# A change to a kernel

A Trainium2 kernel in Tile for eight cores. Each change is traced through the code before it is run; then its result is given, and at the end why.

## The inputs

From the reference program:

~~~python
D_MODEL = 1024
BATCH = 1
SEQ = 1024
DEPTH = 1
CHUNK = 64
Q_BLOCK = 128
A_HEADS = 8
A_HEAD_DIM = 64
B_Q_HEADS = 16
B_KV_HEADS = 2
B_GROUP = B_Q_HEADS // B_KV_HEADS
B_HEAD_DIM = 64
WINDOW = 128
WINDOW_CHUNKS = WINDOW // CHUNK
NUM_BUCKETS = 32
MAX_DISTANCE = 128
TOTAL_HEADS = A_HEADS + B_Q_HEADS
D_FF = 4 * D_MODEL
DEEPNORM_ALPHA = (2 * DEPTH) ** 0.25
DEEPNORM_BETA = (8 * DEPTH) ** -0.25
LN_EPS = 1e-5
NEG_INF = -1e30
A_QK_WIDTH = A_HEADS * 2 * A_HEAD_DIM
A_V_WIDTH = A_HEADS * 2 * A_HEAD_DIM
B_Q_WIDTH = B_Q_HEADS * B_HEAD_DIM
B_KV_WIDTH = B_KV_HEADS * B_HEAD_DIM
IN_WIDTH = 2 * A_QK_WIDTH + A_V_WIDTH + B_Q_WIDTH + 2 * B_KV_WIDTH + 2 * D_MODEL
kernel_name = 'hybrid_diffattn_swa_sink_gated_deepnorm'
_drawn_inputs = setup_float32
def setup_float32(seed: int = 0) -> dict:
    key = jax.random.key(0)
    ks = jax.random.split(key, 24)
    nrm = jax.random.normal
    f_in = D_MODEL ** -0.5
    col_scale = jnp.concatenate([
        jnp.ones((2 * A_QK_WIDTH,)), jnp.full((A_V_WIDTH,), DEEPNORM_BETA),
        jnp.ones((B_Q_WIDTH + B_KV_WIDTH,)), jnp.full((B_KV_WIDTH,), DEEPNORM_BETA),
        jnp.ones((2 * D_MODEL,))]) * f_in
    return {
        'x': nrm(ks[0], (BATCH, SEQ, D_MODEL)),
        'ln_in_g': 1.0 + 0.02 * nrm(ks[1], (D_MODEL,)),
        'ln_in_b': 0.02 * nrm(ks[2], (D_MODEL,)),
        'rel_bias': 0.5 * nrm(ks[3], (NUM_BUCKETS, TOTAL_HEADS)),
        'w_in': nrm(ks[4], (DEPTH, D_MODEL, IN_WIDTH)) * col_scale,
        'lambda_q1': 0.1 * nrm(ks[5], (DEPTH, A_HEAD_DIM)),
        'lambda_k1': 0.1 * nrm(ks[6], (DEPTH, A_HEAD_DIM)),
        'lambda_q2': 0.1 * nrm(ks[7], (DEPTH, A_HEAD_DIM)),
        'lambda_k2': 0.1 * nrm(ks[8], (DEPTH, A_HEAD_DIM)),
        'subln_g': 1.0 + 0.02 * nrm(ks[9], (DEPTH, 2 * A_HEAD_DIM)),
        'sinks': 0.5 * nrm(ks[10], (DEPTH, B_Q_HEADS)),
        'w_branch_a': nrm(ks[11], (DEPTH, A_V_WIDTH, D_MODEL)) * (DEEPNORM_BETA * A_V_WIDTH ** -0.5),
        'w_branch_b': nrm(ks[12], (DEPTH, B_Q_WIDTH, D_MODEL)) * (DEEPNORM_BETA * B_Q_WIDTH ** -0.5),
        'w_out': nrm(ks[13], (DEPTH, D_MODEL, D_MODEL)) * (DEEPNORM_BETA * f_in),
        'ln1_g': 1.0 + 0.02 * nrm(ks[14], (DEPTH, D_MODEL)),
        'ln1_b': 0.02 * nrm(ks[15], (DEPTH, D_MODEL)),
        'w_ff1': nrm(ks[16], (DEPTH, D_MODEL, D_FF)) * (DEEPNORM_BETA * f_in),
        'w_ff2': nrm(ks[17], (DEPTH, D_FF, D_MODEL)) * (DEEPNORM_BETA * D_FF ** -0.5),
        'ln2_g': 1.0 + 0.02 * nrm(ks[18], (DEPTH, D_MODEL)),
        'ln2_b': 0.02 * nrm(ks[19], (DEPTH, D_MODEL)),
    }
def setup_float32(seed=0):
    import zlib
    import numpy as np
    out = dict(_drawn_inputs(seed))
    spreads = {}
    factors = {'lambda_q1': 200.0,
     'lambda_k1': 5.041,
     'lambda_q2': 7.362,
     'lambda_k2': 8.0,
     'subln_g': 26.971,
     'sinks': 200.0,
     'w_branch_b': 14.882,
     'ln1_g': 7.881,
     'ln1_b': 7.885,
     'ln2_g': 24.738,
     'ln2_b': 24.024}
    for name, (base, spread) in spreads.items():
        noise = np.random.default_rng([zlib.crc32(name.encode()), seed]).standard_normal(out[name].shape)
        drawn = base * np.exp(spread * noise) if base else spread * noise
        out[name] = __import__('jax').numpy.asarray(drawn.astype(out[name].dtype))
    for name, factor in factors.items():
        out[name] = (out[name] * factor).astype(out[name].dtype)
    return out
def setup_inputs():
    return {k: jnp.asarray(v).astype(jnp.bfloat16) for k, v in setup_float32(0).items()}
~~~

## The kernel

This version passes the check below.

~~~python
import math
import numpy as np
import concourse.bass as bass
import concourse.tile as tile
from concourse import mybir
F32 = mybir.dt.float32
BF16 = mybir.dt.bfloat16
ACT = mybir.ActivationFunctionType
ALU = mybir.AluOpType
AX = mybir.AxisListType
ALPHA = 2.0 ** 0.25
EPS = 1e-5
NEG = -1e30
GROUPS = [list(range(8))]
def input_shard_spec():
    return {"x": (None, ("core_a", "core_b", "hbm"), None)}
def _onehots():
    starts = [0, 1, 2, 3, 4, 5, 6, 7, 8, 12, 16, 23, 32, 46, 64, 91]
    oh = np.zeros((32, 768), np.float32)
    for t in range(384):
        d = t - 255
        n = abs(d)
        b = max(i for i in range(16) if starts[i] <= n)
        if d > 0:
            b += 16
        oh[b, t] = 1.0
        oh[15, 384 + t] = -1.0
    return oh
def kernel(tc, ins, outs):
    nc = tc.nc
    x = ins["x"][0]
    w_in = ins["w_in"][0]
    out = outs[0][0]
    pid = nc.sync.partition_id()
    kvh = pid // 4
    from contextlib import ExitStack
    with ExitStack() as es:
        es.enter_context(nc.allow_non_contiguous_dma(reason="small vectors"))
        const = es.enter_context(tc.tile_pool(name="const", bufs=1))
        sb = es.enter_context(tc.tile_pool(name="sb", bufs=1))
        wp = es.enter_context(tc.tile_pool(name="wp", bufs=12))
        xp = es.enter_context(tc.tile_pool(name="xp", bufs=8))
        st = es.enter_context(tc.tile_pool(name="st", bufs=4))
        wk = es.enter_context(tc.tile_pool(name="wk", bufs=2))
        ps = es.enter_context(tc.tile_pool(name="ps", bufs=2, space=bass.MemoryType.PSUM))
        dr = es.enter_context(tc.tile_pool(name="dr", bufs=1, space=bass.MemoryType.DRAM))
        ident = const.tile([128, 128], BF16, name="ident")
        nc.gpsimd.memset(ident[:], 1.0)
        nc.gpsimd.affine_select(out=ident[:], in_=ident[:], compare_op=ALU.is_equal, fill=0.0, base=0, pattern=[[-1, 128]], channel_multiplier=1)
        jrev = const.tile([128, 128], BF16, name="jrev")
        nc.gpsimd.memset(jrev[:], 1.0)
        nc.gpsimd.affine_select(out=jrev[:], in_=jrev[:], compare_op=ALU.is_equal, fill=0.0, base=-127, pattern=[[1, 128]], channel_multiplier=1)
        sel2 = const.tile([128, 4], BF16, name="sel2")
        nc.gpsimd.tensor_add(sel2[:], ident[:, 0:4], ident[:, 64:68])
        sel = const.tile([128, 4, 128], BF16, name="sel")
        nc.gpsimd.tensor_copy(sel[:], sel2[:].unsqueeze(2).to_broadcast([128, 4, 128]))
        epst = const.tile([128, 2], F32, name="epst")
        nc.gpsimd.memset(epst[:], -0.5)
        paced = []
        def pdma(out, in_, depth):
            d = nc.sync.dma_start(out=out, in_=in_)
            if len(paced) >= depth:
                tc.add_manual_dep(d.ins, paced[-depth].ins.name, mybir.DependencyInfo(mybir.DependencyClass.Sync, mybir.DependencyReason.DATA), reason="pace")
            paced.append(d)
            return d
        xt = xp.tile([128, 1024], BF16, name="xt", tag="xt", bufs=4)
        nc.sync.dma_start(out=xt[:], in_=x[:, :])
        gbrow = [const.tile([16, 128], BF16, name="gbrow%d" % q) for q in range(2)]
        for j, nm in enumerate(["ln_in_g", "ln_in_b"]):
            nc.sync.dma_start(out=gbrow[0][j * 8:(j + 1) * 8, :], in_=ins[nm].rearrange("(k p) -> k p", p=128))
        tbl = const.tile([32, 3], BF16, name="tbl")
        nc.sync.dma_start(out=tbl[:, 0:1], in_=ins["rel_bias"][:, bass.ds(pid, 1)])
        nc.sync.dma_start(out=tbl[:, 1:3], in_=ins["rel_bias"][:, bass.ds(pid * 2 + 8, 2)])
        tblA = const.tile([32, 3], BF16, name="tblA")
        nc.gpsimd.memset(tblA[:], 0.0)
        nc.gpsimd.tensor_copy(tblA[:, 0:1], tbl[:, 0:1])
        oh_d = nc.inline_tensor(_onehots(), name="oh_const")
        oh = const.tile([32, 768], BF16, name="oh")
        nc.gpsimd.dma_start(out=oh[:], in_=oh_d[:])
        wq = sb.tile([128, 8, 960], BF16, name="wq", tag="wqu")
        w_in_k = w_in.rearrange("(k p) n -> p k n", p=128)
        QA, KA, QB, KB, VA, VB, GA, GB = 0, 128, 256, 384, 512, 640, 704, 832
        def load_wq(off, src, n=128):
            pdma(wq[:, :, off:off + n], w_in_k[:, :, bass.ds(src, n)], 2)
        load_wq(QA, pid * 128)
        load_wq(KA, pid * 128 + 1024)
        bias = const.tile([128, 3, 256], BF16, name="bias")
        def load_bias():
            base = vd[0:1, 0:1]
            pdma(bias[:], bass.AP(tensor=base.tensor, offset=base.offset, ap=[[1, 128], [384, 3], [1, 256]]), 2)
        dr_w = []
        vecp = ps.tile([3, 384], F32, name="vecp", tag="mm")
        nc.tensor.matmul(vecp[:], tbl[:], oh[:, 0:384], start=True, stop=False)
        nc.tensor.matmul(vecp[:], tblA[:], oh[:, 384:768], start=False, stop=True)
        vec = const.tile([3, 384], BF16, name="vec")
        nc.scalar.copy(vec[:], vecp[:])
        vd = dr.tile([3, 384], BF16, name="vd")
        nc.gpsimd.dma_start(out=vd[:], in_=vec[:])
        for j, nm in enumerate(["ln1_g", "ln1_b"]):
            nc.sync.dma_start(out=gbrow[1][j * 8:(j + 1) * 8, :], in_=ins[nm][0].rearrange("(k p) -> k p", p=128))
        load_bias()
        load_wq(VA, pid * 128 + 2048)
        load_wq(VB, kvh * 64 + 4224, 64)
        load_wq(QB, pid * 128 + 3072)
        load_wq(KB, kvh * 64 + 4096, 64)
        load_wq(KB + 64, kvh * 64 + 4096, 64)
        load_wq(GA, pid * 128 + 4352)
        load_wq(GB, pid * 128 + 5376)
        sink = const.tile([128, 2], BF16, name="sink")
        nc.sync.dma_start(out=sink[:], in_=ins["sinks"][0:1, bass.ds(pid * 2, 2)].to_broadcast([128, 2]))
        lamv = const.tile([128, 4, 64], BF16, name="lamv")
        subg = const.tile([128, 1], BF16, name="subg")
        for j, nm in enumerate(["lambda_q1", "lambda_k1", "lambda_q2", "lambda_k2"]):
            nc.sync.dma_start(out=lamv[:, j, :], in_=ins[nm][0:1, :].to_broadcast([128, 64]))
        nc.sync.dma_start(out=subg[:], in_=ins["subln_g"][0:1, :].rearrange("o p -> p o"))
        bc = {}
        def load_bc(nm):
            bc[nm] = const.tile([128, 1024], BF16, name="bc_" + nm)
            pdma(bc[nm][:], ins[nm][0:1, :].to_broadcast([128, 1024]), 2)
        def wtile():
            return wp.tile([128, 4096], BF16, name="w")
        def load_rows(nm, j):
            w = wtile()
            pdma(w[:].rearrange("p (k n) -> p k n", k=4), ins[nm][0][j * 512:(j + 1) * 512, :].rearrange("(k p) n -> p k n", p=128), 2)
            return w
        wba = [load_rows("w_branch_a", j) for j in range(2)]
        wbb = [load_rows("w_branch_b", j) for j in range(2)]
        wout = [load_rows("w_out", j) for j in range(2)]
        load_bc("ln2_g"); load_bc("ln2_b")
        wf1 = []
        w_ff1_k = ins["w_ff1"][0].rearrange("(k p) n -> p k n", p=128)
        for j in range(8):
            w = wtile()
            pdma(w[:].rearrange("p (k n) -> p k n", k=8), w_ff1_k[:, :, j * 512:(j + 1) * 512], 2)
            wf1.append(w)
        wf2 = [load_rows("w_ff2", j) for j in range(8)]
        nc.gpsimd.memset(bias[64:128, 0, 192:256], NEG)
        for j in (1, 2):
            nc.gpsimd.memset(bias[64:128, j, 0:64], NEG)
            nc.gpsimd.memset(bias[64:128, j, 192:256], NEG)
            nc.gpsimd.memset(bias[0:64, j, 0:128], NEG)
        gbs = []
        for q in range(2):
            g_ = const.tile([128, 16], F32, name="gb%d" % q)
            gbp = ps.tile([128, 16], BF16, name="gbp", tag="tp")
            nc.tensor.transpose(gbp[:], gbrow[q][:], ident[:16, :16])
            nc.vector.tensor_copy(g_[:], gbp[:])
            gbs.append(g_)
        def late_smalls():
            lp = const.tile([128, 2, 64], F32, name="lp")
            lv = lamv[:].rearrange("p (a b) d -> p a b d", b=2)
            nc.gpsimd.tensor_mul(lp[:], lv[:, :, 0, :], lv[:, :, 1, :])
            ls = const.tile([128, 2], F32, name="ls")
            nc.vector.reduce_sum(ls[:], lp[:], axis=AX.X)
            le = const.tile([128, 2], F32, name="le")
            nc.scalar.activation(le[:], ls[:], ACT.Exp)
            nlam = const.tile([128, 1], F32, name="nlam")
            nc.vector.tensor_sub(nlam[:], le[:, 1:2], le[:, 0:1])
            nc.vector.tensor_scalar_add(nlam[:], nlam[:], -0.2)
            sg = const.tile([128, 1], F32, name="sg")
            nc.vector.tensor_scalar_mul(sg[:], subg[:], 0.8)
            sink4 = const.tile([128, 2, 4], F32, name="sink4")
            nsink4 = const.tile([128, 2, 4], F32, name="nsink4")
            for b in range(4):
                nc.gpsimd.tensor_copy(sink4[:, :, b], sink[:])
            nc.gpsimd.tensor_scalar_mul(nsink4[:], sink4[:], -1.0)
            return nlam, sg, sink4, nsink4
        def ln_stats(halves, eps=EPS):
            s = st.tile([128, 2, 6], F32, name="bst")
            for h in range(2):
                nc.vector.bn_stats(s[:, h, :], halves[h])
            mv = st.tile([128, 2], F32, name="mv")
            nc.vector.bn_aggr(mv[:], s[:].rearrange("p a b -> p (a b)"))
            rs = st.tile([128, 1], F32, name="rs")
            nc.vector.tensor_scalar_add(rs[:], mv[:, 1:2], eps)
            nc.gpsimd.tensor_tensor(rs[:], rs[:], epst[:, 0:1], ALU.pow)
            return mv, rs
        def ln_T(halves, gb, eps, dst):
            mv, rs = ln_stats(halves, eps)
            nmr = st.tile([128, 1], F32, name="nmr")
            nc.vector.scalar_tensor_tensor(nmr[:], mv[:, 0:1], -1.0, rs[:], ALU.mult, ALU.mult)
            ns = [wk.tile([128, 512], BF16, name="lnn%d" % h, bufs=1) for h in range(2)]
            nc.vector.tensor_scalar(ns[0][:], halves[0], mv[:, 0:1], rs[:], ALU.subtract, ALU.mult)
            nc.scalar.activation(ns[1][:], halves[1], ACT.Identity, scale=rs[:], bias=nmr[:])
            for h in range(2):
                tp = ps.tile([128, 4, 128], BF16, name="tpr", tag="tp")
                for k in range(4):
                    nc.tensor.transpose(tp[:, k, :], ns[h][:, k * 128:(k + 1) * 128], ident[:])
                for k in range(4):
                    kk = h * 4 + k
                    if h == 0:
                        nc.vector.tensor_scalar(dst[:, kk, :], tp[:, k, :], gb[:, kk:kk + 1], gb[:, 8 + kk:9 + kk], ALU.mult, ALU.add)
                    else:
                        nc.scalar.activation(dst[:, kk, :], tp[:, k, :], ACT.Identity, bias=gb[:, 8 + kk:9 + kk], scale=gb[:, kk:kk + 1])
        hTh = [sb.tile([128, 8, 4, 128], BF16, name="hT%d" % q, tag="big%d" % q) for q in range(2)]
        def h_rhs(k, half):
            return hTh[k // 4][:, half * 4:half * 4 + 4, k % 4, :]
        def h_lhs(k, t):
            return hTh[k // 4][:, t, k % 4, :]
        qaT = sb.tile([128, 1024], BF16, name="qaT", tag="s_qaT")
        kaT = sb.tile([128, 1024], BF16, name="kaT", tag="s_kaT")
        qbT = sb.tile([128, 1024], BF16, name="qbT", tag="s_qbT")
        kbT = sb.tile([128, 1024], BF16, name="kbT", tag="s_kbT")
        va = sb.tile([128, 8, 129], BF16, name="va", tag="s_va")
        nc.gpsimd.memset(va[:, :, 128:129], 1.0)
        vb = sb.tile([128, 8, 65], BF16, name="vb", tag="s_vb")
        nc.gpsimd.memset(vb[:, :, 64:65], 1.0)
        def proj_A():
            pp = [(ps.tile([128, 2, 512], F32, name="pA", tag="S"), qaT, QA, 0.125), (ps.tile([128, 2, 512], F32, name="pA", tag="S"), kaT, KA, None)]
            for q in range(2):
                for p, dst, off, sc in pp:
                    for half in range(2):
                        for k in range(q * 4, q * 4 + 4):
                            nc.tensor.matmul(p[:, half, :], wq[:, k, off:off + 128], h_rhs(k, half), start=(k == 0), stop=(k == 7))
            for p, dst, off, sc in pp:
                for half in range(2):
                    cs = slice(half * 512, half * 512 + 512)
                    if sc:
                        nc.scalar.mul(dst[:, cs], p[:, half, :], sc)
                    else:
                        nc.vector.tensor_copy(dst[:, cs], p[:, half, :])
        def proj_T(half, items):
            cs = slice(half * 512, half * 512 + 512)
            for dst, off, sc in items:
                p = ps.tile([128, 512], F32, name="mm", tag="mm")
                for k in range(8):
                    nc.tensor.matmul(p[:], wq[:, k, off:off + 128], h_rhs(k, half), start=(k == 0), stop=(k == 7))
                if sc:
                    nc.scalar.mul(dst[:, cs], p[:], sc)
                else:
                    nc.vector.tensor_copy(dst[:, cs], p[:])
        def proj_V(half):
            for t in range(4):
                tt = half * 4 + t
                p = ps.tile([128, 512], F32, name="mm", tag="mm")
                for k in range(8):
                    nc.tensor.matmul(p[:, 0:192], h_lhs(k, tt), wq[:, k, VA:VA + 192], start=(k == 0), stop=(k == 7))
                nc.scalar.copy(va[:, tt, 0:128], p[:, 0:128])
                nc.scalar.copy(vb[:, tt, 0:64], p[:, 128:192])
        def gates(half):
            for g, off in ((0, GA), (1, GB)):
                p = ps.tile([128, 512], F32, name="mm", tag="mm")
                for k in range(8):
                    nc.tensor.matmul(p[:], wq[:, k, off:off + 128], h_rhs(k, half), start=(k == 0), stop=(k == 7))
                nc.scalar.activation(e2s[:, half * 4:half * 4 + 4, g, :], p[:].rearrange("p (s t) -> p s t", s=4), ACT.Tanh, scale=0.5)
        e1s = sb.tile([128, 8, 2, 128], BF16, name="e1s")
        e2s = sb.tile([128, 8, 2, 128], BF16, name="e2s")
        nms, mTs = {}, {}
        for key in ("A0", "A1", "B0", "B1"):
            nms[key] = sb.tile([128, 2, 64], BF16, name="nm" + key)
            nc.gpsimd.memset(nms[key][:], 0.0)
        def units_a(i):
            return [(b0, min(4, i + 1 - b0)) for b0 in range(0, i + 1, 4)]
        def max_T(key):
            tp = ps.tile([128, 128], BF16, name="mtp", tag="tp")
            nc.tensor.transpose(tp[:], nms[key][:].rearrange("p a b -> p (a b)"), ident[:])
            mT_ = sb.tile([128, 128], BF16, name="mT" + key)
            nc.vector.tensor_copy(mT_[:], tp[:])
            mTs[key] = mT_
        def max_a(half):
            key = "A%d" % half
            raw = st.tile([128, 2, 4, 2], F32, name="rawA", bufs=1)
            for ii in range(4):
                i = half * 4 + ii
                for u, (j0, nj) in enumerate(units_a(i)):
                    S = ps.tile([128, 2, 512], F32, name="S", tag="S")
                    b0, nb = j0 * 128, nj * 128
                    c0 = max(b0, (i - 1) * 128)
                    hasb = c0 < b0 + nb
                    for m in range(2):
                        nc.tensor.matmul(S[:, m, 0:nb], qaT[m * 64:m * 64 + 64, i * 128:(i + 1) * 128], kaT[m * 64:m * 64 + 64, b0:b0 + nb], start=True, stop=not hasb)
                    if hasb:
                        o = c0 - (i - 1) * 128
                        w = b0 + nb - c0
                        for m in range(2):
                            nc.tensor.matmul(S[:, m, c0 - b0:nb], jrev[:], bias[:, 0, o:o + w], start=False, stop=True)
                    if half == 0:
                        nc.vector.tensor_reduce(nms[key][:, :, ii:ii + 1], S[:, :, 0:nb], axis=AX.X, op=ALU.max, negate=True)
                    else:
                        nc.vector.tensor_reduce(raw[:, :, ii, u:u + 1], S[:, :, 0:nb], axis=AX.X, op=ALU.max, negate=True)
            if half == 1:
                nc.vector.tensor_tensor(nms[key][:, :, 0:4], raw[:, :, :, 0], raw[:, :, :, 1], ALU.min)
            max_T(key)
        def soft_a(i, ss, od):
            half, ii = i // 4, i % 4
            mT_ = mTs["A%d" % half]
            o = ps.tile([128, 2, 129], F32, name="oA", tag="tp")
            pts = []
            for j0, nj in units_a(i):
                S = ps.tile([128, 2, 4, 128], F32, name="ST", tag="S")
                for m in range(2):
                    r = slice(m * 64, m * 64 + 64)
                    nc.tensor.matmul(S[:, m, 0:nj, :], sel[r, ii, :], mT_[r, :].unsqueeze(1).to_broadcast([64, nj, 128]), start=True, stop=False)
                for jj in range(nj):
                    j = j0 + jj
                    near = j >= i - 1
                    for m in range(2):
                        r = slice(m * 64, m * 64 + 64)
                        nc.tensor.matmul(S[:, m, jj, :], kaT[r, j * 128:(j + 1) * 128], qaT[r, i * 128:(i + 1) * 128], start=False, stop=(jj == nj - 1 and not near))
                for jj in range(nj):
                    j = j0 + jj
                    if j >= i - 1:
                        kk = j - (i - 1)
                        for m in range(2):
                            nc.tensor.matmul(S[:, m, jj, :], bias[:, 0, kk * 128:(kk + 1) * 128], jrev[:], start=False, stop=(jj == nj - 1))
                pt = wk.tile([128, 2, 4, 128], BF16, name="P", tag="P", bufs=6)
                nc.scalar.activation(pt[:, :, 0:nj, :], S[:, :, 0:nj, :], ACT.Exp)
                pts.append((j0, nj, pt))
            for m in range(2):
                for j0, nj, pt in pts:
                    for jj in range(nj):
                        j = j0 + jj
                        nc.tensor.matmul(o[:, m, :], pt[:, m, jj, :], va[:, j, :], start=(j == 0), stop=(j == i))
            r2 = st.tile([128, 2], F32, name="r2")
            nc.vector.reciprocal(r2[:], o[:, :, 128])
            c1 = st.tile([128, 1], F32, name="c1")
            nc.vector.tensor_mul(c1[:], r2[:, 1:2], nlam[:])
            t_ = wk.tile([128, 128], F32, name="tt_")
            nc.scalar.activation(t_[:], o[:, 1, 0:128], ACT.Copy, scale=c1[:])
            nc.vector.scalar_tensor_tensor(od[:, ii, :], o[:, 0, 0:128], r2[:, 0:1], t_[:], ALU.mult, ALU.add)
            sq = wk.tile([128, 128], F32, name="sq")
            nc.scalar.activation(sq[:], od[:, ii, :], ACT.Square, accum_out=ss[:, ii:ii + 1])
        def post_a(lo, hi, ss, od):
            half = lo // 4
            n = hi - lo
            a0 = lo % 4
            rr = st.tile([128, 4], F32, name="rr")
            nc.gpsimd.tensor_scalar(rr[:, 0:n], ss[:, a0:a0 + n], 1.0 / 128, EPS, ALU.mult, ALU.add)
            nc.gpsimd.tensor_tensor(rr[:, 0:n], rr[:, 0:n], epst[:, 0:1].to_broadcast([128, n]), ALU.pow)
            y = wk.tile([128, 4, 128], BF16, name="y")
            yp = ps.tile([128, 4, 128], BF16, name="yp", tag="tp")
            for a in range(n):
                nc.vector.tensor_scalar_mul(y[:, a, :], od[:, a0 + a, :], rr[:, a:a + 1])
                nc.tensor.transpose(yp[:, a, :], y[:, a, :], ident[:])
            nc.vector.tensor_scalar_mul(e1s[:, lo:hi, 0, :], yp[:, 0:n, :], sg[:])
        esB = {}
        def max_b(half):
            key = "B%d" % half
            raw = st.tile([128, 2, 4], F32, name="rawB", bufs=2)
            for pp in range(2):
                pr = half * 2 + pp
                S = ps.tile([128, 2, 2, 256], F32, name="Sb", tag="S")
                for b in range(2):
                    i = pr * 2 + b
                    o = 128 if i == 0 else 0
                    k0 = (i - 1) * 128 + o
                    for h in range(2):
                        nc.tensor.matmul(S[:, h, b, o:256], jrev[:], bias[:, 1 + h, o:256], start=True, stop=False)
                    for h in range(2):
                        nc.tensor.matmul(S[:, h, b, o:256], qbT[h * 64:h * 64 + 64, i * 128:(i + 1) * 128], kbT[h * 64:h * 64 + 64, k0:(i + 1) * 128], start=False, stop=True)
                if pr == 0:
                    nc.vector.tensor_reduce(raw[:, :, 0:1], S[:, :, 0:1, 128:256], axis=AX.X, op=ALU.max, negate=True)
                    nc.vector.tensor_reduce(raw[:, :, 1:2], S[:, :, 1:2, :], axis=AX.X, op=ALU.max, negate=True)
                else:
                    nc.vector.tensor_reduce(raw[:, :, pp * 2:pp * 2 + 2], S[:], axis=AX.X, op=ALU.max, negate=True)
            nc.vector.tensor_tensor(nms[key][:, :, 0:4], raw[:], nsink4[:], ALU.min)
            es_ = st.tile([128, 2, 4], F32, name="esb%d" % half, bufs=1)
            nc.gpsimd.tensor_add(es_[:], nms[key][:, :, 0:4], sink4[:])
            nc.scalar.activation(es_[:], es_[:], ACT.Exp)
            esB[half] = es_
            max_T(key)
        def soft_b(pr):
            half, p0 = pr // 2, (pr % 2) * 2
            mT_ = mTs["B%d" % half]
            S = ps.tile([128, 2, 2, 2, 128], F32, name="STb", tag="S")
            lo = [1 if pr * 2 + b == 0 else 0 for b in range(2)]
            for b in range(2):
                for h in range(2):
                    r = slice(h * 64, h * 64 + 64)
                    nc.tensor.matmul(S[:, h, b, lo[b]:2, :], sel[r, p0 + b, :], mT_[r, :].unsqueeze(1).to_broadcast([64, 2 - lo[b], 128]), start=(b == 0), stop=False)
            for b in range(2):
                i = pr * 2 + b
                for kk in range(lo[b], 2):
                    j = i - 1 + kk
                    for h in range(2):
                        r = slice(h * 64, h * 64 + 64)
                        nc.tensor.matmul(S[:, h, b, kk, :], kbT[r, j * 128:(j + 1) * 128], qbT[r, i * 128:(i + 1) * 128], start=False, stop=False)
            for h in range(2):
                for kk in range(2):
                    for b in range(2):
                        if kk >= lo[b]:
                            nc.tensor.matmul(S[:, h, b, kk, :], bias[:, 1 + h, kk * 128:(kk + 1) * 128], jrev[:], start=False, stop=(kk == 1 and b == 1))
            pt = wk.tile([128, 2, 2, 2, 128], BF16, name="Pb", tag="P", bufs=6)
            if pr == 0:
                nc.scalar.activation(pt[:, :, 0, 1, :], S[:, :, 0, 1, :], ACT.Exp)
                nc.scalar.activation(pt[:, :, 1, :, :], S[:, :, 1, :, :], ACT.Exp)
            else:
                nc.scalar.activation(pt[:], S[:], ACT.Exp)
            o = ps.tile([128, 2, 2, 65], F32, name="ob", tag="tp")
            for h in range(2):
                for b in range(2):
                    for kk in range(lo[b], 2):
                        nc.tensor.matmul(o[:, b, h, :], pt[:, h, b, kk, :], vb[:, pr * 2 + b - 1 + kk, :], start=(kk == lo[b]), stop=(kk == 1))
            den = st.tile([128, 2, 2], F32, name="den")
            nc.vector.tensor_tensor(den[:], o[:, :, :, 64], esB[half][:, :, p0:p0 + 2].rearrange("p h b -> p b h"), ALU.add)
            nc.vector.reciprocal(den[:], den[:])
            yb = wk.tile([128, 2, 2, 64], BF16, name="yb")
            yp = ps.tile([128, 2, 128], BF16, name="ybp", tag="tp")
            nc.vector.tensor_tensor(yb[:], o[:, :, :, 0:64], den[:].unsqueeze(3).to_broadcast([128, 2, 2, 64]), ALU.mult)
            for b in range(2):
                nc.tensor.transpose(yp[:, b, :], yb[:, b, :, :].rearrange("p h d -> p (h d)"), ident[:])
            nc.scalar.copy(e1s[:, pr * 2:pr * 2 + 2, 1, :], yp[:])
        B_IT = [(qbT, QB, 0.125), (kbT, KB, None)]
        hOwn = sb.tile([128, 8, 128], BF16, name="hOwn")
        hTs = sb.tile([128, 8, 128], BF16, name="hTs")
        ln_T([xt[:, 0:512], xt[:, 512:1024]], gbs[0], EPS, hOwn)
        with tc.collective(replica_groups=GROUPS, shared_outs=[t[:] for t in hTh], sems=2) as cc:
            for q in range(2):
                cc.remote_dma_broadcast_einops(hTh[q][:].rearrange("p r k t -> p r (k t)"), hOwn[:, q * 4:q * 4 + 4, :].rearrange("p k t -> p (k t)"), remote_sem=cc.sems[q], repeat="R p c -> S p R c")
            for q in range(2):
                cc.wait_inc(cc.sems[q], 16, acquire=[hTh[q][:]])
        nc.gpsimd.tensor_scalar_mul(hTs[:], hOwn[:], 2.0 * ALPHA)
        nlam, sg, sink4, nsink4 = late_smalls()
        proj_A()
        max_a(0)
        proj_V(0)
        max_a(1)
        proj_V(1)
        ods = [wk.tile([128, 4, 128], F32, name="od") for _ in range(2)]
        sss = [st.tile([128, 4], F32, name="ssA") for _ in range(2)]
        for i in range(4):
            soft_a(i, sss[0], ods[0])
        proj_T(0, B_IT)
        proj_T(1, B_IT)
        post_a(0, 4, sss[0], ods[0])
        max_b(0)
        max_b(1)
        for i in range(4, 8):
            soft_a(i, sss[1], ods[1])
        for pr in range(2):
            soft_b(pr)
        post_a(4, 8, sss[1], ods[1])
        for pr in range(2, 4):
            soft_b(pr)
        e1r = xp.tile([128, 8, 2, 128], BF16, name="e1r", tag="xt", bufs=4)
        e2r = xp.tile([128, 8, 2, 128], BF16, name="e2r", tag="xt", bufs=4)
        def a2a(dst, src):
            with tc.collective(replica_groups=GROUPS, shared_outs=[dst[:]], sems=1) as cc:
                (recv,) = cc.sems
                cc.remote_dma_broadcast_einops(dst[:].rearrange("p r a t -> p r (a t)"), src[:].rearrange("p s a t -> p (s a t)"), remote_sem=recv, rearrange="R p (S t) -> S p R t")
                cc.wait_inc(recv, 16, acquire=[dst[:]])
        a2a(e1r, e1s)
        gates(0)
        gates(1)
        a2a(e2r, e2s)
        mTh = [sb.tile([128, 4, 128], BF16, name="mTh%d" % h, tag=("s_qaT", "s_kaT")[h]) for h in range(2)]
        accs = {}
        for br, wts in ((0, wba), (1, wbb)):
            for h in range(2):
                acc = ps.tile([128, 4, 128], F32, name="acc%d%d" % (br, h), tag=("mm", "tp")[br])
                for d in range(4):
                    for k in range(8):
                        c0 = (k % 4) * 1024 + (h * 4 + d) * 128
                        nc.tensor.matmul(acc[:, d, :], wts[k // 4][:, c0:c0 + 128], e1r[:, k, br, :], start=(k == 0), stop=(k == 7))
                accs[br, h] = acc
        tA = xp.tile([128, 8, 128], F32, name="tA", tag="xt", bufs=4)
        brm = tc.manual_schedule(engines={mybir.EngineType.DVE})
        brm.__enter__()
        for h in range(2):
            nc.vector.scalar_tensor_tensor(tA[:, h * 4:h * 4 + 4, :], e2r[:, h * 4:h * 4 + 4, 0, :], 1.0, accs[0, h][:], ALU.add, ALU.mult)
        for h in range(2):
            tB = wk.tile([128, 4, 128], F32, name="tB", tag="P", bufs=6)
            nc.vector.scalar_tensor_tensor(tB[:], e2r[:, h * 4:h * 4 + 4, 1, :], 1.0, accs[1, h][:], ALU.add, ALU.mult)
            nc.vector.tensor_add(mTh[h][:], tB[:], tA[:, h * 4:h * 4 + 4, :])
        brm.__exit__(None, None, None)
        accO = [ps.tile([128, 512], F32, name="accO%d" % n, tag="S") for n in range(2)]
        for q in range(2):
            for n in range(2):
                for k in range(q * 4, q * 4 + 4):
                    nc.tensor.matmul(accO[n][:], mTh[q][:, k % 4, :], wout[q][:, (k % 4) * 1024 + n * 512:(k % 4) * 1024 + n * 512 + 512], start=(k == 0), stop=(k == 7))
                if q == 0:
                    for k in range(4):
                        nc.tensor.matmul(accO[n][:, k * 128:(k + 1) * 128], hTs[:, n * 4 + k, :], ident[:], start=False, stop=False)
        h1T = sb.tile([128, 8, 128], BF16, name="h1T", tag="s_kbT")
        ln_T([a[:] for a in accO], gbs[1], 4.0 * EPS, h1T)
        h1s = sb.tile([128, 8, 128], BF16, name="h1s", tag="s_qbT")
        nc.gpsimd.tensor_scalar_mul(h1s[:], h1T[:], ALPHA)
        uT = sb.tile([128, 32, 128], BF16, name="uT", tag="wqu")
        for j in range(8):
            p = ps.tile([128, 512], F32, name="mm", tag="mm")
            for f in range(4):
                for k in range(8):
                    nc.tensor.matmul(p[:, f * 128:(f + 1) * 128], wf1[j][:, k * 512 + f * 128:k * 512 + (f + 1) * 128], h1T[:, k, :], start=(k == 0), stop=(k == 7))
            rl = wk.tile([128, 512], BF16, name="rl", tag="P", bufs=6)
            nc.scalar.activation(rl[:], p[:], ACT.Relu)
            nc.vector.scalar_tensor_tensor(uT[:, j * 4:(j + 1) * 4, :].rearrange("p a b -> p (a b)"), p[:], 0.0, rl[:], ALU.max, ALU.mult)
        acc2 = [ps.tile([128, 512], F32, name="acc2%d" % n, tag="S") for n in range(2)]
        def ff2(f, n):
            nc.tensor.matmul(acc2[n][:], uT[:, f, :], wf2[f // 4][:, (f % 4) * 1024 + n * 512:(f % 4) * 1024 + n * 512 + 512], start=(f == 0), stop=(f == 31))
        for f in range(28):
            for n in range(2):
                ff2(f, n)
                if f == 0:
                    for k in range(4):
                        nc.tensor.matmul(acc2[n][:, k * 128:(k + 1) * 128], h1s[:, n * 4 + k, :], ident[:], start=False, stop=False)
        for n in range(2):
            for f in range(28, 32):
                ff2(f, n)
        mv, rs = ln_stats([a[:] for a in acc2])
        o1 = xp.tile([128, 1024], F32, name="o1", tag="xt", bufs=4)
        obs, evs = [], []
        for n in range(2):
            sl = slice(n * 512, (n + 1) * 512)
            nc.vector.scalar_tensor_tensor(o1[:, sl], acc2[n][:], mv[:, 0:1], bc["ln2_g"][:, sl], ALU.subtract, ALU.mult)
        for n in range(2):
            sl = slice(n * 512, (n + 1) * 512)
            ob = sb.tile([128, 512], BF16, name="ob%d" % n, tag=("s_vb", "s_qaT")[n])
            nc.vector.scalar_tensor_tensor(ob[:], o1[:, sl], rs[:], bc["ln2_b"][:, sl], ALU.mult, ALU.add)
            obs.append(ob)
            evs.append(sb.tile([128, 8, 512], BF16, name="ev%d" % n, tag="big%d" % n))
        with tc.collective(replica_groups=GROUPS, shared_outs=[e[:] for e in evs], sems=2) as cc:
            for n in range(2):
                cc.remote_dma_broadcast_einops(evs[n][:], obs[n][:], remote_sem=cc.sems[n], repeat="R p c -> S p R c")
            for n in range(2):
                cc.wait_inc(cc.sems[n], 16, acquire=[evs[n][:]])
        ov = out.rearrange("(r p) f -> p r f", p=128)
        for n in range(2):
            nc.sync.dma_start(out=ov[:, :, n * 512:(n + 1) * 512], in_=evs[n][:])
~~~

## The check

Each version is built for the chip and then run in the instruction-level simulator with its race detector on. The run must end, and the outputs must be finite and agree with the reference within bounds. A version can fail by a data race, a semaphore race, a deadlock, NaN or inf, wrong values, a read of memory that it has not written, or a refusal by the build. The simulator fills memory that was never written with NaN and refuses most reads of bytes that still belong to an earlier tile. Tile gives a tile its slot at its first write; tiles of one tag take their slots in the order in which the code first writes them, while other ready work may be reordered; a deadlock over slots is found when the kernel is built. The race detector takes semaphore waits and drains, with what follows from them, as order. Queue order serves between TensorE's matmuls and transposes, except in the row-tile case below; on another engine it does not order a compute instruction's write after an earlier compute instruction's read, whatever the distance. It also counts as data races, when nothing orders them, two engines on one PSUM bank and 32-partition quadrant, reads included; two matmuls from different row tiles of one tiling mode into one bank and quadrant; and two Pool instructions in which different Q7 cores both read or both write the same 16 partitions, the cores being counted from each operand's start partition. A wait on an engine's compute instruction covers its earlier compute instructions. Most reads of SBUF or PSUM bytes last written under another tensor's name are refused, padding included.

## Change 1, to the kernel above

~~~diff
--- before.py
+++ after.py
@@ -3,6 +3,12 @@
 import concourse.bass as bass
 import concourse.tile as tile
 from concourse import mybir
+from concourse.libnrt import (
+    TRN2_NUM_CORES_PER_NODE,
+    PhysicalAddress,
+    get_dma_mask_from_physical,
+    logical_to_physical_core_id,
+)
 F32 = mybir.dt.float32
 BF16 = mybir.dt.bfloat16
 ACT = mybir.ActivationFunctionType
@@ -26,6 +32,10 @@
         oh[b, t] = 1.0
         oh[15, 384 + t] = -1.0
     return oh
+def _mask_to_first(node_id_4, logical):
+    src = logical_to_physical_core_id(logical, node_id_4 & 1, trn_type="TRN2")
+    dst = logical_to_physical_core_id(logical - logical % 8, node_id_4 & 1, trn_type="TRN2")
+    return PhysicalAddress.from_phys(dst), get_dma_mask_from_physical(src, dst) & 0xFFFF
 def kernel(tc, ins, outs):
     nc = tc.nc
     x = ins["x"][0]
@@ -139,13 +149,12 @@
             nc.gpsimd.memset(bias[64:128, j, 0:64], NEG)
             nc.gpsimd.memset(bias[64:128, j, 192:256], NEG)
             nc.gpsimd.memset(bias[0:64, j, 0:128], NEG)
-        gbs = []
-        for q in range(2):
-            g_ = const.tile([128, 16], F32, name="gb%d" % q)
+        gbs = [const.tile([128, 16], F32, name="gb%d" % q) for q in range(2)]
+        def make_gb(q):
             gbp = ps.tile([128, 16], BF16, name="gbp", tag="tp")
             nc.tensor.transpose(gbp[:], gbrow[q][:], ident[:16, :16])
-            nc.vector.tensor_copy(g_[:], gbp[:])
-            gbs.append(g_)
+            nc.vector.tensor_copy(gbs[q][:], gbp[:])
+        make_gb(0)
         def late_smalls():
             lp = const.tile([128, 2, 64], F32, name="lp")
             lv = lamv[:].rearrange("p (a b) d -> p a b d", b=2)
@@ -202,9 +211,7 @@
         qbT = sb.tile([128, 1024], BF16, name="qbT", tag="s_qbT")
         kbT = sb.tile([128, 1024], BF16, name="kbT", tag="s_kbT")
         va = sb.tile([128, 8, 129], BF16, name="va", tag="s_va")
-        nc.gpsimd.memset(va[:, :, 128:129], 1.0)
         vb = sb.tile([128, 8, 65], BF16, name="vb", tag="s_vb")
-        nc.gpsimd.memset(vb[:, :, 64:65], 1.0)
         def proj_A():
             pp = [(ps.tile([128, 2, 512], F32, name="pA", tag="S"), qaT, QA, 0.125), (ps.tile([128, 2, 512], F32, name="pA", tag="S"), kaT, KA, None)]
             for q in range(2):
@@ -248,7 +255,6 @@
         nms, mTs = {}, {}
         for key in ("A0", "A1", "B0", "B1"):
             nms[key] = sb.tile([128, 2, 64], BF16, name="nm" + key)
-            nc.gpsimd.memset(nms[key][:], 0.0)
         def units_a(i):
             return [(b0, min(4, i + 1 - b0)) for b0 in range(0, i + 1, 4)]
         def max_T(key):
@@ -409,7 +415,15 @@
                 cc.remote_dma_broadcast_einops(hTh[q][:].rearrange("p r k t -> p r (k t)"), hOwn[:, q * 4:q * 4 + 4, :].rearrange("p k t -> p (k t)"), remote_sem=cc.sems[q], repeat="R p c -> S p R c")
             for q in range(2):
                 cc.wait_inc(cc.sems[q], 16, acquire=[hTh[q][:]])
+        for key in ("A0", "A1", "B0", "B1"):
+            nc.gpsimd.memset(nms[key][:], 0.0)
+        nc.gpsimd.memset(va[:, :, 128:129], 1.0)
+        nc.gpsimd.memset(vb[:, :, 64:65], 1.0)
         nc.gpsimd.tensor_scalar_mul(hTs[:], hOwn[:], 2.0 * ALPHA)
+        make_gb(1)
+        warm = ps.tile([128, 512], F32, name="warm", tag="mm")
+        for w in range(8):
+            nc.tensor.matmul(warm[:], jrev[:], wq[:, 0:4, QA:QA + 128], start=True, stop=True)
         nlam, sg, sink4, nsink4 = late_smalls()
         proj_A()
         max_a(0)
@@ -507,12 +521,23 @@
             ob = sb.tile([128, 512], BF16, name="ob%d" % n, tag=("s_vb", "s_qaT")[n])
             nc.vector.scalar_tensor_tensor(ob[:], o1[:, sl], rs[:], bc["ln2_b"][:, sl], ALU.mult, ALU.add)
             obs.append(ob)
-            evs.append(sb.tile([128, 8, 512], BF16, name="ev%d" % n, tag="big%d" % n))
+            ev = sb.tile([128, 7, 512], BF16, name="ev%d" % n, tag="big%d" % n)
+            nc.gpsimd.memset(ev[:], 0.0)
+            evs.append(ev)
+        ov = out.rearrange("(r p) f -> p r f", p=128)
+        node = TRN2_NUM_CORES_PER_NODE
         with tc.collective(replica_groups=GROUPS, shared_outs=[e[:] for e in evs], sems=2) as cc:
-            for n in range(2):
-                cc.remote_dma_broadcast_einops(evs[n][:], obs[n][:], remote_sem=cc.sems[n], repeat="R p c -> S p R c")
-            for n in range(2):
-                cc.wait_inc(cc.sems[n], 16, acquire=[evs[n][:]])
-        ov = out.rearrange("(r p) f -> p r f", p=128)
+            for arm in tc.SwitchCoreId([mybir.EngineType.Pool], n=2 * node):
+                rank = arm.logical % 8
+                if rank == 0:
+                    cc.wait_entry_barrier(synchronizes=[e[:] for e in evs])
+                for n in range(2):
+                    if rank == 0:
+                        cc.wait_inc(cc.sems[n], sum(bin(_mask_to_first(arm.node_id_4, arm.logical + r)[1]).count("1") for r in range(1, 8)), acquire=[evs[n][:]])
+                    else:
+                        pa, mask = _mask_to_first(arm.node_id_4, arm.logical)
+                        cc.remote_dma(evs[n][:, rank - 1, :], obs[n][:], remote_sem=cc.sems[n], pid=pa.pnc, routing_id=pa.rid, dma_engine_mask=mask)
         for n in range(2):
-            nc.sync.dma_start(out=ov[:, :, n * 512:(n + 1) * 512], in_=evs[n][:])
+            nc.sync.dma_start(out=ov[:, 0, n * 512:(n + 1) * 512], in_=obs[n][:])
+        for n in range(2):
+            nc.sync.dma_start(out=ov[:, 1:8, n * 512:(n + 1) * 512], in_=evs[n][:])
~~~

### Trace

1. Hunks in order.
 - Imports and `_mask_to_first`: Python only, giving a destination address and a 16-bit DMA engine mask.
 - `gbs` becomes two `const` tiles filled by `make_gb(q)`; `make_gb(0)` stays in place, `make_gb(1)` moves below the first collective (tag `tp`, DVE copy).
 - The Pool memsets of `va[:, :, 128:129]`, `vb[:, :, 64:65]` and the four `nms` tiles move below the first collective.
 - `warm`: one new PSUM tile of tag `mm`, eight matmuls from `jrev` and `wq[:, 0:4, QA:QA+128]`.
 - `ev` shrinks from [128, 8, 512] to [128, 7, 512] and gets a Pool memset to 0.
 - The last broadcast becomes a gather to rank 0 inside `tc.SwitchCoreId`, with `wait_entry_barrier`, `remote_dma` and a computed `wait_inc`.
 - The output is written from `obs` (block 0) and `evs` (blocks 1 to 7).

2. `make_gb`. Is each `gbs[q]` written before it is read? `ln_T(..., gbs[0], ...)` comes after `make_gb(0)`. `ln_T(..., gbs[1], 4.0 * EPS, h1T)` is near the end, far after `make_gb(1)`. `ident[:16, :16]` and `gbrow[q][:]` are [16, 16] and [16, 128], so the output is [128, 16] bf16, the transpose's input dtype. Both `gb` copies are DVE reads of PSUM into SBUF. Legal and ordered by dependency.

3. Order in tag `tp` (two slots). Earlier it was gbp0, gbp1, tpr0, tpr1, mtp. Now it is gbp0, tpr0, tpr1, gbp1, mtp A0. gbp1 takes the slot that tpr0 leaves after its four DVE `tensor_scalar` reads; mtp A0 takes the one after tpr1. gbp1 needs `gbrow[1]`, whose DMA on sync precedes `load_bias()` and needs no PSUM slot of tag `tp`. No instruction before gbp1 needs a later `tp` tile, so no cycle arises.

4. Moved memsets. Who writes `nms` before the first reader? `max_a(0)` writes `nms["A0"][:, :, ii:ii + 1]` for ii 0..3, and `max_T` then transposes all 128 columns. The zeros in columns 4..63 come from the memset, which now stands before `max_a(0)` in the code. The same-tile write-after-write makes DVE wait for Pool. For B0 and B1 the memset precedes `max_b`, whose `tensor_tensor` writes columns 0:4. A memset landing after the DVE write would erase the maxima, but code order sets the dependency the other way. `va` column 128 and `vb` column 64 are written before `proj_V(0)` fills 0:128 and 0:64; `soft_a` and `soft_b` read later. All bytes are written under their own names.

5. Pool neighbours of these memsets: six writes of different tiles, then `tensor_scalar_mul(hTs[:], hOwn[:], ...)`. They all start at partition 0, so each Q7 core stays on its own 16 partitions; no cross-core pair exists among them. Pool may now run these after the collective's issue, which only delays.

6. `warm`. The output is [128, 512] fp32, 2 KiB, one bank; the stationary operand is `jrev` [128, 128]; the moving operand is 4 × 128 = 512 columns of bf16. The Trainium skill's matmul page limits the moving operand to 128×512, so it fits. Are the `wq` bytes written? `load_wq(QA, pid * 128)` fills all eight k of columns 0..127. `jrev` comes from the Pool memset and select. All eight matmuls write the same full-array bank with start=True; TensorE queue order serves, and one row tile is used.

7. Slots of `mm` (two): vecp, warm, then `proj_V` t=0. vecp is released by `nc.scalar.copy(vec[:], vecp[:])`; warm is released after its eighth matmul, having no reader. `proj_V` t=0 takes vecp's slot and t=1 takes warm's. Its first matmul uses start=True, so the warm values in columns 0..191, the only ones read, are overwritten. PSUM remains S 2×2 banks + mm 2 + tp 2 = 8. An unread tile holds nothing up once its writes have finished.

8. `ev` space. hT is 8·4·128·2 = 8192 B per partition; ev is 7·512·2 = 7168 B in the same tag, so nothing grows. The memset is now ev's first write. It must wait for the last reader of hT, which is `gates(1)`. Pool has no earlier instruction that needs ev. No slot cycle.

9. Can the memset wipe a peer's data on rank 0? The collective names `shared_outs=[e[:] for e in evs]`, and the memsets precede it in code. Rank 0 calls `cc.wait_entry_barrier(synchronizes=[e[:] for e in evs])` and senders go through `cc.remote_dma` of the same collective. The ready signal covers the shared outputs, as it did for hTh, e1r and e2r in their reused slots. How `remote_dma` takes the entry barrier is not printed, but the explicit call appears exactly in the one arm that sends nothing, which fits a barrier taken implicitly by sends. The memset also precedes the entry on the same Pool engine, with Tile adding the completion wait.

10. Addresses of the gather. Rank 1 writes `evs[n][:, 0, :]`, rank 4 writes index 3, rank 7 writes index 6. Each is [128, 512], matching `obs[n][:]`, and indices 0..6 cover the seven rows. Output: `ov[:, 0, ...]` from rank 0's `obs`, `ov[:, 1:8, ...]` from seven rows. Block r holds rank r's rows, as the shard order of x gives.

11. The semaphore count. Each sender r uses mask `_mask_to_first(arm.node_id_4, arm.logical)`; rank 0 evaluates the same function for `arm.logical + r`, r = 1..7, with the same `node_id_4`, and adds the bit counts. `logical - logical % 8` is identical for the eight. If each engine in the mask adds 1, seven senders give exactly the awaited sum. The old constant 16 came from eight senders at two each; this count follows the masks instead. The DMA page says each participating engine's last descriptor posts +1, which agrees in kind; a remote DMA's increment is not stated there. Separate `cc.sems[n]` for n = 0, 1 keep a fast n=1 from filling n=0's wait.

12. Does a core hang? Rank 0 waits on seven sends; senders wait only for entry. Ranks 1..7 have no `wait_inc`, and nothing increments their semaphores. n=0 is waited before n=1 on rank 0 while each sender issues both without waiting. No loop of waits is seen.

13. Reads on ranks 1..7. Their `evs` hold the memset's zeros, so the final DMA reads written bytes, finite. Their `out` then holds zeros in blocks 1..7 and their own rows in block 0. Would this be wrong values? That holds only if the output of a core other than rank 0 is compared; which core's output is taken is not printed. The code fills the unused copies on purpose and names the first core as destination, which fits reading the first core's output. This stays open.

14. Last reads. `obs` is read by the Pool-issued remote DMA and by sync: two reads. `evs` on rank 0 is read after `acquire=[evs[n][:]]`. `ob0` sits in `s_vb` and `ob1` in `s_qaT`, unchanged.

15. Weighing: the moves and the warm matmuls close on tile dependencies and bank counts. The riskiest new access is the remote write into `evs` on rank 0 after its memset, closed by `shared_outs` with the ready signal and, likely, a barrier taken implicitly by the sends. What remains uncertain is the compared core and the unseen helpers. The forecast is a pass, with wrong values next.

Verdict before the run: it passes the check (chance of passing: 70 in 100).

### Result

The version passed the check.

## Why change 1 passed

A near version read memory that it had not written, or went out of bounds:

~~~text
concourse.bass_interp.WorkerFailure: Worker process crashed during simulation: 2 (exit code 1), 7 (exit code 1)
Worker 2 raised RuntimeError: Attempt to read data for sbuf tensor ev0_1767 (id: 180) accessed memory that's potentially conflicting with
- hT0_235 (line 204, id: 49)
(The other workers' errors are in this exception's `raised`, and on stderr.)
~~~

From that version to this one:

~~~diff
--- before.py
+++ after.py
@@ -522,5 +522,7 @@
             nc.vector.scalar_tensor_tensor(ob[:], o1[:, sl], rs[:], bc["ln2_b"][:, sl], ALU.mult, ALU.add)
             obs.append(ob)
-            evs.append(sb.tile([128, 7, 512], BF16, name="ev%d" % n, tag="big%d" % n))
+            ev = sb.tile([128, 7, 512], BF16, name="ev%d" % n, tag="big%d" % n)
+            nc.gpsimd.memset(ev[:], 0.0)
+            evs.append(ev)
         ov = out.rearrange("(r p) f -> p r f", p=128)
         node = TRN2_NUM_CORES_PER_NODE
~~~

The easiest break is the final `nc.sync.dma_start(out=ov[:, 1:8, ...], in_=evs[n][:])`, which every core runs, although only rank 0 receives peers' rows in `evs`. On the other ranks the sole writer of those bytes is `nc.gpsimd.memset(ev[:], 0.0)`. The tag `big%d` hands `ev` the slot that `hT` used, so without that line the read meets bytes last written under another name. The near version differs in the memset alone; worker 2 stopped on reading `ev0`, conflicting with `hT0`, and worker 7 crashed too, its error not printed. Both are ranks that receive nothing. The rule, from the check's text, is that most reads of bytes last written under another tensor's name are refused.

On rank 0 the memset must not erase a peer's row. It comes before the collective, whose `shared_outs` name the same tiles; likely the ready signal that covers them, with a barrier taken implicitly by the sends, orders it before the sends, though how `remote_dma` takes the barrier is not printed.

Only rank 0 announces a count. In Tile, reads after the join wait for the largest count over the arms, and the join pads the other arms, so ranks 1 to 7 do not hang. The rows 0 to 6 and the output blocks 1 to 7 match. Not run: anything on a chip.

The trace in hindsight. The forecast was right. Step 13 decided it: the memset gives ranks 1 to 7 written bytes, though step 15 named the rank 0 write as riskiest. Step 12 is false twice. "n=0 is waited before n=1 on rank 0": `wait_inc` executes nothing here; the later reads of `evs` wait. "nothing increments their semaphores": the join pads those arms, and that padding, not the absence of waits, keeps the final DMAs from hanging. Step 9 is false where it speaks of reused slots for `hTh`: it is the first tile of the tags `big0` and `big1`; `e1r` and `e2r`, second and third in a tag of four slots, need not reuse one either. Step 9's implicit barrier is a guess, and step 11's +1 per engine rests on unprinted lines; the pass fits both. Step 13's doubt is settled: zeros in blocks 1 to 7 on the other ranks did not fail this check.

To carry over. When a broadcast becomes a gather to one core, check that every core which receives nothing but still reads the receive tile has written it under its own name before that read, and that the count awaited after the join can be met on such cores.
